# A change to a kernel

A Trainium2 kernel in raw Bass. Each change is traced through the code before it is run; then its result is given, and at the end why.

## The inputs

From the reference program:

~~~python
D_MODEL = 1024
BATCH = 1
SEQ = 256
DEPTH = 1
DEC_BATCH = 8
DEC_SEQ = 16
PAST_LEN = 512
CHUNK = 64
DK_A = 128
DV_A = 128
H_A = (D_MODEL // 2) // DV_A
QK_A = H_A * DK_A
V_A = H_A * DV_A
QKV_A = 2 * QK_A + V_A
CONV_W = 4
N_B = 64
H_B = (D_MODEL // 2) // N_B
D_B = H_B * N_B
W_LORA = 64
A_LORA = 64
G_LORA = 128
SHIFT_W = 3 * D_B + W_LORA + A_LORA + G_LORA
OFF_ALPHA = QKV_A
OFF_BETA = OFF_ALPHA + H_A
OFF_Z = OFF_BETA + H_A
OFF_RWKV = OFF_Z + V_A
OFF_MERGE = OFF_RWKV + SHIFT_W
IN_W = OFF_MERGE + 2 * D_MODEL
N_EXPERTS = 64
TOP_K = 8
N_GROUPS = 8
TOPK_GROUPS = 4
D_EXPERT = 256
D_SHARED = 256
ROUTED_SCALE = 2.5
DN_ALPHA = (2 * DEPTH) ** 0.25
DN_BETA = (8 * DEPTH) ** -0.25
LN_EPS = 1e-5
GN_EPS = 64e-5
RMS_EPS = 1e-6
kernel_name = 'hybrid_gdn_rwkv7_moe_stream_step'
~~~

The reference program's inputs, by name, type and shape:

~~~text
x_prompt: float32 [1, 256, 1024]
x_sample: float32 [8, 16, 1024]
c_prompt: float32 [1, 1024]
c_sample: float32 [8, 1024]
state_gdn_conv: float32 [1, 8, 3, 1536]
state_gdn: float32 [1, 8, 4, 128, 128]
state_rwkv_shift: float32 [1, 8, 1, 1792]
state_rwkv: float32 [1, 8, 8, 64, 64]
w_ada: float32 [1, 1024, 6144]
b_ada: float32 [1, 6144]
w_in: float32 [1, 1024, 5896]
conv_w: float32 [1, 4, 1536]
a_log: float32 [1, 4]
dt_bias: float32 [1, 4]
gdn_norm_w: float32 [1, 128]
mu_shift: float32 [1, 1792]
w0: float32 [1, 512]
w2: float32 [1, 64, 512]
a0: float32 [1, 512]
a2: float32 [1, 64, 512]
g2: float32 [1, 128, 512]
k_k: float32 [1, 512]
k_a: float32 [1, 512]
r_k: float32 [1, 8, 64]
lnx_g: float32 [1, 512]
lnx_b: float32 [1, 512]
p_a: float32 [1, 512, 1024]
p_b: float32 [1, 512, 1024]
w_o: float32 [1, 1024, 1024]
ln1_g: float32 [1, 1024]
ln1_b: float32 [1, 1024]
router_w: float32 [1, 1024, 64]
router_bias: float32 [1, 64]
we_gate: float32 [1, 64, 1024, 256]
we_up: float32 [1, 64, 1024, 256]
we_down: float32 [1, 64, 256, 1024]
ws_gate: float32 [1, 1024, 256]
ws_up: float32 [1, 1024, 256]
ws_down: float32 [1, 256, 1024]
ln2_g: float32 [1, 1024]
ln2_b: float32 [1, 1024]
~~~

## The kernel

This version passes the check below. Parts that the changes do not touch are left out, as marked.

~~~python
import concourse.bass as bass
from concourse import mybir
from contextlib import ExitStack
F32 = mybir.dt.float32
I32 = mybir.dt.int32
ALU = mybir.AluOpType
ACT = mybir.ActivationFunctionType
AX = mybir.AxisListType
P = 128
D = 1024
KC = D // P
SEQ = 256
NSEQ, LS = 8, 16
TILES = 3
T = TILES * P
HA = 4
HB, NB = 8, 64
PAIRS = HB // 2
DB = HB * NB
QKV = 3 * HA * P
QB = QKV // P
SHIFT_W = 3 * DB + 64 + 64 + 128
RB = SHIFT_W // P
OFF_ALPHA = QKV
OFF_Z = QKV + 2 * HA
OFF_RWKV = OFF_Z + HA * P
OFF_MERGE = OFF_RWKV + SHIFT_W
NE, NG, TG, DE = 64, 8, 4, 256
GE = NE // NG
ROUTED_SCALE = 2.5
DN_ALPHA = 2 ** 0.25
LN_EPS, GN_EPS, RMS_EPS, L2_EPS = 1e-5, 64e-5, 1e-6, 1e-6
EXP_NEG_HALF = 0.6065306597126334
QW = 3 + SEQ + NSEQ * (LS + 3)
RW = 1 + SEQ + NSEQ * (LS + 1)
ORDER = [2, 0, 1]
LEVELS = [4, 7, 7]
INV0 = [0, 12, 33]
RING = 3
BIG = 1e30
NOWHERE = 65536
N_ACT = 8
ROUND = 6
C_ADA, C_CONV, C_MU, C_W0, C_A0, C_KK, C_KA, C_RK = 0, 48, 96, 110, 114, 118, 122, 126
def hybrid_kernel(nc, x_prompt, x_sample, c_prompt, c_sample, state_gdn_conv, state_gdn,
# ... lines 46 to 51 left out
    with ctx:
        def sb(name, shape):
            return ctx.enter_context(nc.sbuf_tensor(name, shape, F32))
        sems = {}
        def S(name):
            if name not in sems:
                sems[name] = ctx.enter_context(nc.semaphore(name))
            return sems[name]
        class Steps:
            def __init__(self, eng, own):
                self.eng, self.own, self.n = eng, own, {}
            def do(self, ins, name=None, hold=True):
                name = name or self.own
                self.n[name] = self.n.get(name, 0) + 1
                ins.then_inc(S(name), 1)
                if hold:
                    self.eng.wait_ge(S(name), self.n[name])
        def flat(t, n, off=0):
            names = "abcd"[:len(t.shape) - 1]
            ap = t[tuple([slice(None)] * len(t.shape))]
            if len(names) > 1:
                ap = ap.rearrange(f"p {' '.join(names)} -> p ({' '.join(names)})")
            return ap[:, off:off + n]
# ... lines 75 to 80 left out
        seq_cols = sb("seq_cols", [P, NSEQ, P])
# ... lines 82 to 87 left out
        gnw = sb("gnw", [P, P])
# ... lines 89 to 94 left out
        rwp = sb("rwp", [P, RB, RW])
        zs = sb("zs", [P, TILES, DB])
# ... lines 97 to 105 left out
        F1, F3 = F13[:, 0], F13[:, 1]
        c_mid = sb("c_mid", [P, PAIRS, 2])
        e_mid = sb("e_mid", [P, PAIRS, 2])
# ... lines 109 to 111 left out
        NT = sb("NT", [P, 512])
        aT = sb("aT", [P, 512])
        MT = sb("MT", [P, HB, 512])
        inv = sb("inv", [P, 4, 3, 512])
        X, XT, T1, NL = inv[:, 0], inv[:, 1], inv[:, 2], inv[:, 3]
# ... lines 117 to 119 left out
        Zb = states[:, 512:1024]
# ... lines 121 to 123 left out
        stat = sb("stat", [P, 3, 16])
        slot_ids = ctx.enter_context(nc.sbuf_tensor("slot_ids", [P, ROUND, 2], I32))
        slot_gate = sb("slot_gate", [P, ROUND])
        most = ctx.enter_context(nc.sbuf_tensor("most", [P, 1], I32))
        tok_id = sb("tok_id", [P, TILES, 2])
        h_rows = nc.dram_tensor("h_rows", [T, D], F32).ap()
        y_rows = nc.dram_tensor("y_rows", [T * N_ACT, D], F32).ap()
# ... lines 131 to 148 left out
        DT = flat(xs, 512)
        Vt, R, vn, Kd, Ot = [flat(xs, 512, 512 * i) for i in range(1, 6)]
        gb = Ot
        vt, F3t, F4t, Zp, W1n, sp = [flat(xs, 512, 512 * i) for i in range(6)]
        Ss = flat(ring, 4096).rearrange("p (s h v) -> p s h v", s=NSEQ, h=HA)
        Zs = flat(ring, 4096, 4096).rearrange("p (s b v) -> p s b v", s=NSEQ, b=PAIRS)
        Zraw = flat(ring, 4096, 8192).rearrange("p (s b v) -> p s b v", s=NSEQ, b=PAIRS)
        sm = flat(ring, 4096, 8192).rearrange("p (a w s c) -> p a w s c", a=2, w=2, s=NSEQ)
        zout = flat(MT, 512)
        head_rows = NT[0:8, :]
# ... lines 159 to 163 left out
        mg_w = [flat(ring, 2048, 16 * T + 2048 * i).rearrange("p (k n) -> p k n", k=KC) for i in range(3)]
        pab = [flat(t, 4096).rearrange("p (k n) -> p k n", k=4) for t in (rwp, qkv)]
        w_o_sb = [flat(ring, 4096, 8192).rearrange("p (k n) -> p k n", k=KC),
                  flat(rwp, 4096).rearrange("p (k n) -> p k n", k=KC)]
        merged = flat(MT, 8 * T).rearrange("p (b t) -> p b t", b=8)
        mtmp = flat(MT, 2 * T, 8 * T).rearrange("p (a t) -> p a t", a=2)
        ga_tok = [t.rearrange("p (k n) -> p k n", k=2) for t in (flat(ring, 2 * D, 16 * T), flat(rwp, 2 * D))]
        ln_rows = flat(qkv, 4096).rearrange("p (a n) -> p a n", a=4)
        rw_sb = flat(rwp, 512, 4096).rearrange("p (a n) -> p a n", a=KC)
        r_bias = flat(rwp, NE, 4608)
        lt = flat(MT, 1024)
        wd_ring = flat(inv, 6144).rearrange("p (a k n) -> p a k n", a=3, k=2)
        h2_tok = flat(MT, 3 * D).rearrange("p (t n) -> p t n", t=3)
        xt = flat(MT, 2 * D).rearrange("p (a n) -> p a n", a=2)
        hgT = flat(MT, 2 * D, 2 * D).rearrange("p (a k c) -> p a k c", a=2, k=KC)
        obuf = [flat(zs, D), flat(gate, D)]
        sil = flat(zs, 2 * DE, D).rearrange("p (a n) -> p a n", a=2)
        act_t = flat(gate, 2 * DE, D).rearrange("p (a n) -> p a n", a=2)
        actT = flat(rwp, 2 * DE, 4672).rearrange("p (a n) -> p a n", a=2)
        onehot = flat(qkv, 2 * TILES * P, 4096).rearrange("p (a t c) -> p a t c", a=2, t=TILES)
        slot_rows = flat(states, TILES * NE * 3).rearrange("p (t e c) -> p t e c", t=TILES, c=3)
# ... lines 185 to 192 left out
        bank = [ctx.enter_context(nc.psum_tensor(f"bank{i}", [P, 512], F32)) for i in range(8)]
        def rw_bank(h):
            return bank[[6, 7, 4, 5][h % 4]]
        MG_STEPS = {(1, "kv"): [7], (1, "av"): [2, 3], (1, "ry"): [6, 7, 2],
                    (2, "g"): [0], (2, "kq"): [1], (2, "kv"): [7], (2, "av"): [2, 3], (2, "ry"): [6, 7, 2]}
        MG_END, mg_n = [0, 1], 0
        for key, banks in MG_STEPS.items():
            MG_STEPS[key] = [(mg_n + i, bk) for i, bk in enumerate(banks)]
            mg_n += len(banks)
        MG_END = [(mg_n + i, bk) for i, bk in enumerate(MG_END)]
        GA_STEPS = [(which, kind, j) for which in range(2) for kind in range(2) for j in range(2)]
        def ga_bank(i):
            return [0, 1, 2, 3, 2, 3, 2, 3][i]
        def level_half(ap, l, odd):
            return ap.rearrange("p (b two x) -> p b two x", two=2, x=1 << l)[:, :, odd, :]
        def upd_bank(h, j):
            return (6 if h % 2 == 0 else 2) + j
        def seqs(ap, n=LS):
            return ap.rearrange("p (s t) -> p s t", s=NSEQ)
        def tok(t):
            return slice(t * P, (t + 1) * P)
        def col(c):
            return par[:, c:c + 1]
# ... lines 216 to 218 left out
        RING_IN = [(OFF_RWKV, 512), (OFF_RWKV + 512, 512), (OFF_RWKV + 1024, 512), (OFF_RWKV + 1536, 256),
                   (OFF_Z, 512), (0, 512), (512, 512), (1024, 512)]
        N_ADA = 12
        RING_BASE = [len(range(i, N_ADA + len(RING_IN), RING)) for i in range(RING)]
        RING_MG = [RING_BASE[i] + len(range(i, 8, 3)) for i in range(RING)]
        RING_END = [RING_MG[0] + 2, RING_MG[1] + 1, RING_MG[2] + 1]
        NP_Z, NP_QKV, NP_MG, NP_END = RB, RB + 3, RB + QB + 3, RB + QB + 3 + 16
        def rounds(eng, task, n_task):
            full = (n_task - 3) // ROUND
            for u in range(ROUND):
                task(0, u)
            with eng.Fori(1, full) as i:
                for u in range(ROUND):
                    task(i, u)
            for n in range(full * ROUND, n_task):
                task(n // ROUND, n % ROUND)
        def expert_of(pre, i, u):
            return i * ROUND + u if pre == "a" else i * (ROUND // 2) + u // 2
        def first_slot(pre, u):
            return 0 if pre == "a" else P * (1 + u % 2)
        def weight_slot(pre, u):
            return (u + 1) % 3 if pre == "a" else u % 3
        def done(pre, name, k=0):
            shared = {"gu": 32, "wd": 16}.get(name, 0) if k == 0 else 0
            if pre == "a":
                return shared
            if name in ("xg", "sc"):
                return 16 * NE // 2
            if name in ("gu", "wd"):
                return shared + {"gu": 32, "wd": 16}[name] * sum(weight_slot("a", n) == k for n in range(NE))
            return NE
# ... lines 250 to 254 left out
            def fill(ap, value):
                st.do(pool.memset(ap, value))
            def where(ap, pattern, base, cm, op=ALU.is_ge, other=0.0):
                st.do(pool.affine_select(out=ap, in_=ap, compare_op=op, fill=other, base=base,
                                         pattern=pattern, channel_multiplier=cm))
            def diagonal(ap, lead, n, width):
                where(ap, lead + [[-width, n], [0, width]], 0, 1)
                where(ap, lead + [[width, n], [0, width]], width - 1, -1)
# ... lines 263 to 336 left out
            def mark():
                pool.sem_inc(S("dma_go"))
            def routed(pre, n_task):
                def gather(i, u):
                    pool.wait_ge(S("r_ids"), i * ROUND + u + 1 + done(pre, "ids"))
                    if not (isinstance(i, int) and i * ROUND + u < 2):
                        pool.wait_ge(S("r_turn"), i * ROUND + u - 1 + done(pre, "turn"))
                    mark()
                    pool.indirect_dma_start(xt[:, u % 2, :], None, h_rows,
                                            bass.IndirectOffsetOnAxis(slot_ids[:, u % ROUND, 0:1], 0),
                                            bounds_check=T - 1, oob_is_err=False
                                            ).then_inc(S(f"r_xg{u % 2}"), 16)
                def scatter(i, u):
                    pool.wait_ge(S("r_oA"), i * ROUND + u + 1 + done(pre, "oA"))
                    pool.wait_ge(S("r_oD"), i * ROUND + u + 1 + done(pre, "oD"))
                    mark()
                    pool.indirect_dma_start(y_rows, bass.IndirectOffsetOnAxis(slot_ids[:, u % ROUND, 1:2], 0),
                                            obuf[u % 2], None, bounds_check=N_ACT * T - 1, oob_is_err=False
                                            ).then_inc(S(f"r_sc{u % 2}"), 16)
                def task(i, u):
                    n = i * ROUND + u if isinstance(i, int) else None
                    if n is None or n + 3 < n_task:
                        gather(i, u + 3)
                    if n is None or n >= 1:
                        scatter(i, u - 1)
# ... lines 362 to 375 left out
        def _(sp_):
            def load(dst, src, name):
                sp_.dma_start(dst, src).then_inc(S(name), 16)
            load(c_sb[0:1, :], c_prompt, "c_in")
            load(c_sb[1:9, :], c_sample, "c_in")
# ... lines 381 to 421 left out
            sp_.wait_ge(S("out"), n_out)
            sp_.wait_ge(S("seq_ev"), HA)
            sp_.dma_start(gdn_s[0].rearrange("s h k v -> k s h v"), Ss).then_inc(S("out"), 16)
            sp_.wait_ge(S("z_ev"), 16)
# ... lines 426 to 431 left out
            for i in range(8):
                if i >= 3:
                    sp_.wait_ge(S("proj_mm"), NP_MG + 2 * (i - 3) + 2)
                load(mg_w[i % 3], w_in_v[:, :, OFF_MERGE + 256 * i:OFF_MERGE + 256 * (i + 1)], f"ring{i % 3}")
            sp_.wait_ge(S("branch_done"), 3)
            for i in range(2):
                sp_.wait_ge(S(f"ring{i}"), 16 * RING_MG[i])
# ... lines 439 to 459 left out
            def col_w(w):
                return w.rearrange("(k p) n -> p k n", p=P)
            def dyn(w, e):
                return w[0, bass.ds(e, 1)].rearrange("e (k p) n -> p (e k) n", p=P)
# ... lines 464 to 467 left out
            def routed(pre, n_task):
                def task(i, u):
# ... lines 470 to 473 left out
                    elif pre == "a" and n == 0:
                        sp_.wait_ge(S("x1"), 3)
                        sp_.wait_ge(S("gat_mm"), 8)
                    elif pre == "a" and n == 2:
# ... lines 478 to 508 left out
        def _(act):
            st = Steps(act, "act_chain")
            def load(dst, src, name):
                act.dma_start(dst, src).then_inc(S(name), 16)
            def f(out, in_, func, name=None, hold=True, **kw):
                st.do(act.activation(out, in_, func, **kw), name, hold)
            def lengths(n):
                act.wait_ge(S("len_mm"), n)
                f(len_rows, bank[n - 1][0:8, 0:T], ACT.Sqrt, "len_ev", hold=False, bias=L2_EPS)
            def root(ap, k):
                act.wait_ge(S("var_in"), k)
                f(ap, ap, ACT.Sqrt, "var_root", hold=False)
# ... lines 521 to 545 left out
            def projected(n):
                act.wait_ge(S("proj_mm"), n + 1)
                b = bank[4 + n % 4]
                row, pad = (rwp[:, n, :], 1) if n < RB else (qkv[:, n - NP_QKV, :], 3)
                f(row[:, pad:pad + SEQ], b[:, 0:SEQ], ACT.Copy, hold=False)
                f(row[:, pad + SEQ:].rearrange("p (s t) -> p s t", s=NSEQ)[:, :, pad:], seqs(b[:, SEQ:T]),
                  ACT.Copy, "proj_ev", hold=False)
            def conv_silu(j):
                act.wait_ge(S("conv_sum"), j + 1)
                f(qkv[:, j, 0:T], conv_acc[:, j % 2, :], ACT.Silu, "conv_silu", hold=False)
            def merge_gates(steps):
                for b, bk in steps:
                    act.wait_ge(S("proj_mm"), NP_MG + b + 1)
                    f(sg[:, b, :], bank[bk][:, 0:T], ACT.Sigmoid, "proj_ev", hold=False)
            def mg(q, key):
                merge_gates(MG_STEPS.get((q, key), []))
# ... lines 562 to 608 left out
            for q, t in enumerate(ORDER):
# ... lines 610 to 617 left out
                for l in range(1, LEVELS[q]):
                    for g in range(3):
                        n = INV0[q] + 3 * l + g
                        act.wait_ge(S("inv_t1"), n + 1)
                        if (q, l, g) == (0, 1, 2):
                            act.wait_ge(S("out"), 16 * 52)
                        f(T1[:, g], bank[g][:, :], ACT.Copy, "inv_t1e", hold=False)
                act.wait_ge(S("kv_t"), q + 1)
                f(Vt, bank[2][:, :], ACT.Copy, "vt_a", hold=False)
                mg(q, "kv")
                root(stat[:, 0, 0:4], 2 * q + 1)
                mg(q, "av")
                for i, dst in enumerate((vt, F3t, F4t)):
                    act.wait_ge(S("rt_t"), 3 * q + i + 1)
                    f(dst, bank[[7, 0, 1][i]][:, :], ACT.Copy, "rtok", hold=False)
                act.wait_ge(S("w1_mm"), q + 1)
                f(W1n, bank[2][:, :], ACT.Copy, "w1n", hold=False, scale=-1.0)
                act.wait_ge(S("sp_mm"), q + 1)
                f(sp, bank[3][:, :], ACT.Copy, "sp", hold=False)
                mg(q, "ry")
                root(stat[:, 1, 0:8], 2 * q + 2)
                if t == 2:
                    for i in range(8):
                        act.wait_ge(S("z_turned"), 8 + i + 1)
                        f(flat(ring, 512, 8192 + 512 * i), bank[i % 4][:, :], ACT.Copy, "z_ev", hold=False)
            act.wait_ge(S("z_turned"), 17)
            f(zout, bank[0][:, :], ACT.Copy, "z_ev", hold=False)
            merge_gates(MG_END)
            for i in range(4):
                act.wait_ge(S("ga_t"), i + 1)
                f(ga_rows[:, 512 * i:512 * i + 512], bank[[4, 5, 6, 4][i]][0:9, :], ACT.Copy, "ga_r", hold=False)
            act.wait_ge(S("merged"), 8)
            for i, (which, kind, j) in enumerate(GA_STEPS):
                act.wait_ge(S("gat_mm"), i + 1)
                f(ga_tok[which][:, kind, 512 * j:512 * j + 512], bank[ga_bank(i)][:, :], ACT.Copy, "gat_ev", hold=False)
            for t in range(3):
                root(stat[:, 1, 1:2], 7 + t)
            act.wait_ge(S("route_mm"), 1)
            f(rt[:, 0:3, :], bank[6][:, 0:3 * NE].rearrange("p (t e) -> p t e", t=3), ACT.Sigmoid, "scores", hold=False)
            for i in range(6):
                act.wait_ge(S("x_turned"), 12 + i + 1)
                f(h2_tok[:, i // 2, 512 * (i % 2):512 * (i % 2) + 512], bank[i][:, :], ACT.Copy, "h2_tok", hold=False)
            act.wait_ge(S("h2_tok"), 6)
            for t in range(3):
                load(h_rows[tok(t), :], h2_tok[:, t, :], "h_out")
            for j in range(3):
# ... lines 664 to 679 left out
                def turned(i, u):
                    act.wait_ge(S("r_turn"), i * ROUND + u + 1 + done(pre, "turn"))
                    act.activation(hgT[:, u % 2, 0:4, :].rearrange("p k c -> p (k c)"), bank[0][:, :], ACT.Copy
                                   ).then_inc(S("r_hgA"), 1)
                def out_half(i, u):
                    act.wait_ge(S("r_dn_mm"), i * ROUND + u + 1 + done(pre, "dn_mm"))
                    if not (isinstance(i, int) and i * ROUND + u < 2):
                        act.wait_ge(S(f"r_sc{u % 2}"), i * 48 + 16 * ((u - 2) // 2 + 1) + done(pre, "sc", u % 2))
                    act.activation(obuf[u % 2][:, 0:512], bank[4][:, :], ACT.Copy).then_inc(S("r_oA"), 1)
                def task(i, u):
                    n = i * ROUND + u if isinstance(i, int) else None
                    if n is None or n + 1 < n_task:
                        turned(i, u + 1)
                    act.wait_ge(S("r_gu_mm"), i * ROUND + u + 1 + done(pre, "gu_mm"))
                    act.activation(sil[:, u % 2, :], bank[[2, 3, 7][u % 3]][:, 0:DE], ACT.Silu
                                   ).then_inc(S("r_silu"), 1)
                    if n is None or n >= 1:
                        out_half(i, u - 1)
                    act.wait_ge(S("r_ta"), i * ROUND + u + 1 + done(pre, "ta"))
                    act.activation(actT[:, u % 2, :], bank[[2, 3, 7][u % 3]][:, 0:2 * P], ACT.Copy
                                   ).then_inc(S("r_actT"), 1)
# ... lines 701 to 712 left out
        def _(dve):
            st = Steps(dve, "dve_chain")
            V = nc.vector
            def tt(out, a, b, op, name=None, hold=True):
                st.do(V.tensor_tensor(out, a, b, op), name, hold)
            def ts(out, a, s1, s2, op0, op1=None, name=None, hold=True):
                if op1 is None:
                    st.do(V.tensor_scalar(out, a, s1, None, op0), name, hold)
                else:
                    st.do(V.tensor_scalar(out, a, s1, s2, op0, op1), name, hold)
            def stt(out, a, s, b, op0, op1, name=None, hold=True):
                st.do(V.scalar_tensor_tensor(out=out, in0=a, scalar=s, in1=b, op0=op0, op1=op1), name, hold)
            def cp(out, a, name=None, hold=True):
                st.do(V.tensor_copy(out, a), name, hold)
            def rsum(out, a, name=None):
                st.do(V.tensor_reduce(out, a, AX.X, ALU.add), name)
            def over(ap, n):
                return ap.unsqueeze(2).broadcast_to([P, ap.shape[1], n])
            def inv_root(ap, scale, eps, k):
                ts(ap, ap, scale, eps, ALU.mult, ALU.add, "var_in")
                dve.wait_ge(S("var_root"), k)
                st.do(V.reciprocal(ap, ap))
# ... lines 735 to 748 left out
            for b in (8, 16, 32, 40):
                ts(modT[:, b:b + 8, :], modT[:, b:b + 8, :], 1.0, None, ALU.add)
            def modulate(before, shift, scale, banks):
                for i in range(6):
                    t, k0 = i // 2, 4 * (i % 2)
                    dve.wait_ge(S("x_turned"), before + i + 1)
                    src = bank[banks[i]][:, :].rearrange("p (k t) -> p k t", k=4)
                    out = hT[:, k0:k0 + 4, tok(t)]
                    sc, sh = modT[:, scale + k0:scale + k0 + 4, :], modT[:, shift + k0:shift + k0 + 4, :]
                    if t < 2:
                        tt(out, src, over(sc[:, :, 0], P), ALU.mult)
                        tt(out, out, over(sh[:, :, 0], P), ALU.add, "hT")
                    else:
                        for k in range(4):
                            o = seqs(out[:, k, :])
                            tt(o, seqs(src[:, k, :]), over(sc[:, k, 1:9], LS), ALU.mult)
                            tt(o, o, over(sh[:, k, 1:9], LS), ALU.add, "hT" if k == 3 else None)
# ... lines 766 to 853 left out
            for q, t in enumerate(ORDER):
# ... lines 855 to 899 left out
                if t == 2:
                    for h in range(HA):
                        if h >= 2:
                            dve.wait_ge(S("seq_mm"), h - 1)
                        for w in range(2):
                            src = qkv[:, 4 * (1 - w) + h, tok(2)]
# ... lines 906 to 915 left out
                dve.wait_ge(S("yr_mm"), q + 1)
                tt(vn.rearrange(four, h=4), bank[4][:, :].rearrange(four, h=4), over(beta[:, t, :], P), ALU.mult, "vn")
                dve.wait_ge(S("av_mm"), q + 1)
                tt(Ot, Ot, bank[5][:, :], ALU.add)
                if t < 2:
                    for h in range(4):
                        stt(Sg[:, tok(h)], Sg[:, tok(h)], eg[:, 8 + 8 * h:9 + 8 * h], bank[6][:, tok(h)],
                            ALU.mult, ALU.add)
                else:
                    def by_seq(h):
                        if h >= 2:
                            dve.wait_ge(S("seq_upd"), h - 1)
                        tt(sm[:, h % 2, 0], vn[:, tok(h)].unsqueeze(1).broadcast_to([P, NSEQ, P]),
                           over(seq_rows[:, :], P), ALU.mult, "seq_rhs", hold=False)
                    by_seq(0)
                    for h in range(4):
                        if h < 3:
                            by_seq(h + 1)
                        tt(Ss[:, :, h, :], Ss[:, :, h, :], over(eg[:, 8 + 8 * h:16 + 8 * h], P), ALU.mult)
                        dve.wait_ge(S("seq_upd"), h + 1)
                        for j in range(2):
                            sl = Ss[:, 4 * j:4 * j + 4, h, :]
                            tt(sl, sl, bank[upd_bank(h, j)][:, :].rearrange("p (s v) -> p s v", s=4), ALU.add,
                               "seq_ev" if j else None, hold=False)
                tt(R, Ot, Ot, ALU.mult)
                rsum(stat[:, 0, 0:4], R.rearrange(four, h=4))
                inv_root(stat[:, 0, 0:4], 1.0 / P, RMS_EPS, 2 * q + 1)
                tt(Ot.rearrange(four, h=4), Ot.rearrange(four, h=4), over(stat[:, 0, 0:4], P), ALU.mult)
                tt(Ot.rearrange(four, h=4), Ot.rearrange(four, h=4),
                   gnw[:, :].unsqueeze(1).broadcast_to([P, 4, P]), ALU.mult)
                tt(zs[:, t, :], zs[:, t, :], Ot, ALU.mult, "gdn_done")
                if t < 2:
                    tt(Zp.rearrange(four, h=4), Zb[:, :].rearrange(four, h=4), over(e_mid[:, :, t], P), ALU.mult, "zp")
                else:
                    for b in range(PAIRS):
                        if b >= 2:
                            dve.wait_ge(S("seq_mm"), HA + b - 1)
                        for w, src in enumerate((F1[:, b, tok(2)], rwp[:, b, tok(2)])):
                            tt(sm[:, b % 2, w], src.unsqueeze(1).broadcast_to([P, NSEQ, P]), seq_cols[:, :, :],
                               ALU.mult, "seq_in" if w else None, hold=False)
                dve.wait_ge(S("ry_mm"), q + 1)
                Y, Y2 = T1[:, 0], T1[:, 1]
                cp(Y, bank[4][:, :])
                if t < 2:
                    tt(Zb[:, :].rearrange(four, h=4), bank[5][:, :].rearrange(four, h=4),
                       blk64[:, :].unsqueeze(1).broadcast_to([P, 4, P]), ALU.mult)
                    tt(Zb[:, :], Zb[:, :], Zp, ALU.add)
                    tt(Zb[:, :].rearrange(four, h=4), Zb[:, :].rearrange(four, h=4), over(e_tot[:, :, t], P),
                       ALU.mult)
                else:
                    tt(Y, Y, bank[0][:, :], ALU.add)
                    def pair_by_seq(b):
                        if b >= 2:
                            dve.wait_ge(S("seq_upd"), HA + b - 1)
                        for w, src in enumerate((sp, vt)):
                            tt(sm[:, b % 2, w], src[:, tok(b)].unsqueeze(1).broadcast_to([P, NSEQ, P]),
                               over(seq_rows[:, :], P), ALU.mult, "seq_rhs" if w else None, hold=False)
                    upd = flat(inv, 1024).rearrange("p (s v) -> p s v", s=NSEQ)
                    pair_by_seq(0)
                    for b in range(PAIRS):
                        if b < PAIRS - 1:
                            pair_by_seq(b + 1)
                        dve.wait_ge(S("seq_upd"), HA + b + 1)
                        for j in range(2):
                            tt(upd[:, 4 * j:4 * j + 4, :],
                               bank[upd_bank(b, j)][:, :].rearrange("p (s v) -> p s v", s=4),
                               blk64[:, :].unsqueeze(1).broadcast_to([P, 4, P]), ALU.mult)
                        tt(upd, upd, Zs[:, :, b, :], ALU.add)
                        tt(Zs[:, :, b, :], upd, over(e_seq[:, b, :], P), ALU.mult, "seq_ev")
# ... lines 985 to 998 left out
                dve.wait_ge(S("gate_ev"), 3)
                tt(gate[:, t, :], gate[:, t, :], Y, ALU.mult, "branch_done")
            for i in range(6):
                dve.wait_ge(S("y_t"), i + 1)
# ... lines 1003 to 1011 left out
            def layernorm(t, src_banks, which, name):
                kind = int(t == 2)
                for j in range(2):
                    half = slice(512 * j, 512 * j + 512)
                    tt(lt[:, half], src_banks[j], ga_tok[which][:, kind, 512 * j:512 * j + 512],
                       ALU.mult)
                    stt(xs[:, t, half], xs[:, t, half], DN_ALPHA, lt[:, half], ALU.mult, ALU.add)
                    st.do(V.bn_stats(stat[:, 0, 6 * j:6 * j + 6], xs[:, t, half]))
                st.do(V.bn_aggr(stat[:, 1, 0:2], stat[:, 0, 0:12]))
                inv_root(stat[:, 1, 1:2], 1.0, LN_EPS, 7 + 3 * which + t)
                ts(xs[:, t, :], xs[:, t, :], stat[:, 1, 0:1], stat[:, 1, 1:2], ALU.subtract, ALU.mult)
                tt(xs[:, t, :], xs[:, t, :], ln_rows[:, 2 * which, :], ALU.mult)
                tt(xs[:, t, :], xs[:, t, :], ln_rows[:, 2 * which + 1, :], ALU.add, name)
            dve.wait_ge(S("gat_ev"), 8)
            dve.wait_ge(S("ln_in"), 16 * 6)
            dve.wait_ge(S("x_in"), 64)
            for t in range(TILES):
                dve.wait_ge(S("wo_mm"), 2 * t + 2)
                if t == 0:
                    dve.wait_ge(S("wo_mm"), 6)
                layernorm(t, [bank[[4, 5, 6, 7, 0, 1][2 * t + j]][:, :] for j in range(2)], 0, "x1")
            modulate(6, 24, 32, [2, 3, 4, 5, 6, 7])
            dve.wait_ge(S("scores"), 1)
            cp(count_up, bank[7][:, P:2 * P])
            for t in range(TILES):
                ts(tok_id[:, t, 0:1], bank[7][:, 0:1], float(P * t - NOWHERE), None, ALU.add)
                ts(tok_id[:, t, 1:2], bank[7][:, 0:1], float(N_ACT), float(N_ACT * P * t - 1 - NOWHERE),
                   ALU.mult, ALU.add, "tok_id")
            for t in range(TILES):
# ... lines 1041 to 1051 left out
                tt(choice.rearrange("p (g e) -> p g e", g=NG), choice.rearrange("p (g e) -> p g e", g=NG),
                   over(gsel, GE), ALU.add)
                st.do(V.max(g8[:, 16:24], choice))
                st.do(V.match_replace(tmp, g8[:, 16:24], choice, -2.0 * BIG))
# ... lines 1056 to 1072 left out
                def spread(i, u):
                    e = expert_of(pre, i, u)
                    for t in range(TILES):
                        last = V.tensor_scalar(onehot[:, u % 2, t, :], count_up, float(first_slot(pre, u)),
                                               pos[:, t, bass.ds(e, 1)], ALU.add, ALU.is_equal)
                    last.then_inc(S("r_hot"), 1)
                def ids(i, u):
                    dve.wait_ge(S("r_ids_mm"), i * ROUND + u + 1 + done(pre, "ids_mm"))
                    V.tensor_copy(slot_gate[:, u % ROUND:u % ROUND + 1], bank[6][:, 2:3])
                    V.tensor_scalar(slot_ids[:, u % ROUND, :], bank[6][:, 0:2], float(NOWHERE), None, ALU.add
                                    ).then_inc(S("r_ids"), 1)
                def turned(i, u):
                    dve.wait_ge(S("r_turn"), i * ROUND + u + 1 + done(pre, "turn"))
                    V.tensor_copy(hgT[:, u % 2, 4:8, :].rearrange("p k c -> p (k c)"), bank[1][:, :]
                                  ).then_inc(S("r_hgD"), 1)
                def out_half(i, u):
                    dve.wait_ge(S("r_dn_mm"), i * ROUND + u + 1 + done(pre, "dn_mm"))
                    if not (isinstance(i, int) and i * ROUND + u < 2):
                        dve.wait_ge(S(f"r_sc{u % 2}"), i * 48 + 16 * ((u - 2) // 2 + 1) + done(pre, "sc", u % 2))
                    V.tensor_copy(obuf[u % 2][:, 512:1024], bank[5][:, :]).then_inc(S("r_oD"), 1)
# ... lines 1093 to 1129 left out
        def _(pe):
            st = Steps(pe, "pe_chain")
            mm, tr = nc.tensor.matmul, nc.tensor.transpose
            def sig(ins, name):
                st.do(ins, name, hold=False)
            pe.wait_ge(S("pool_chain"), n_ident[0])
            pe.wait_ge(S("c_silu"), 1)
            for k in range(KC):
                last = tr(bank[1][:, 9 * k:9 * k + 9], c_sb[:, tok(k)], ident[0:9, 0:9])
            sig(last, "start_t")
            def turn_x(banks, name):
                for i in range(6):
                    t, k0 = i // 2, 4 * (i % 2)
                    for k in range(4):
                        last = tr(bank[banks[i]][:, tok(k)], xs[:, t, (k0 + k) * P:(k0 + k + 1) * P], ident[:, :])
                    sig(last, name)
            pe.wait_ge(S("start_ev"), 1)
            with pe.Fori(0, N_ADA // RING) as i:
                for u in range(RING):
                    pe.wait_ge(S(f"ring{u}"), i * 16 + 16)
                    for k in range(KC):
                        last = mm(bank[[3, 4, 6][u]][32 * (k % 4):32 * (k % 4) + 9, :], cT[:, k, :],
                                  ring[:, u, k, :], start=(k < 4), stop=(k >= 4))
# ... lines 1153 to 1173 left out
            def ring_wait(n):
                u = n % RING
                ring_n[u] += 1
                pe.wait_ge(S(f"ring{u}"), 16 * ring_n[u])
                return u
            pe.wait_ge(S("hT"), 6)
            def project(n, u, c):
                if n >= 4:
                    pe.wait_ge(S("proj_ev"), n - 3)
                for k in range(KC):
                    last = mm(bank[4 + n % 4][:, 0:T], ring[:, u, k, tok(c)], hT[:, k, :],
                              start=(k == 0), stop=(k == KC - 1))
                sig(last, "proj_mm")
            def project_ring(j, blocks):
                u = (N_ADA + j) % RING
                if blocks[0] == 0:
                    ring_wait(N_ADA + j)
                first = sum(w // P for _, w in RING_IN[:4]) + 3 + 4 * (j - 5) if j > 4 else 4 * j
                for c in blocks:
                    project(first + c, u, c)
# ... lines 1194 to 1276 left out
            def merge_gates(steps):
                for b, bk in steps:
                    i = b // 2
                    if b % 2 == 0:
                        pe.wait_ge(S(f"ring{i % 3}"), 16 * (RING_BASE[i % 3] + i // 3 + 1))
                    for k in range(KC):
                        last = mm(bank[bk][:, 0:T], mg_w[i % 3][:, k, tok(b % 2)], hT[:, k, :],
                                  start=(k == 0), stop=(k == KC - 1))
                    sig(last, "proj_mm")
                    mg_done[0] = NP_MG + b + 1
            def mg(q, key):
                merge_gates(MG_STEPS.get((q, key), []))
            def mg_left():
                if mg_done[0]:
                    pe.wait_ge(S("proj_ev"), mg_done[0])
            for q, t in enumerate(ORDER):
                kind = int(t == 2)
                if q:
                    pe.wait_ge(S("branch_done"), q)
                mg_left()
                q_ = [qkv[:, h, tok(t)] for h in range(4)]
# ... lines 1298 to 1359 left out
                else:
                    for h in range(4):
                        pe.wait_ge(S("seq_in"), h + 1)
                        for w in range(2):
                            for s in range(NSEQ):
# ... lines 1365 to 1384 left out
                if t == 2:
                    for h in range(4):
                        pe.wait_ge(S("seq_rhs"), h + 1)
                        if h >= 2:
                            pe.wait_ge(S("seq_ev"), h - 1)
                        for j in range(2):
                            last = mm(bank[upd_bank(h, j)][:, :], Kd[:, tok(h)],
                                      sm[:, h % 2, 0, 4 * j:4 * j + 4, :].rearrange("p s v -> p (s v)"),
                                      start=True, stop=True)
                        sig(last, "seq_upd")
                mg(q, "av")
                pe.wait_ge(S("gdn_done"), q + 1)
                mg_left()
                for i, src in enumerate((rwp[:, 8:12, :], F3, rwp[:, 4:8, :])):
                    for b in range(PAIRS):
                        last = tr(bank[[7, 0, 1][i]][:, tok(b)], src[:, b, tok(t)], ident[:, :])
                    sig(last, "rt_t")
                pe.wait_ge(S("rtok"), 3 * q + 3)
                def head_cols(h):
                    return slice(NB * h, NB * h + NB)
                xt_h = [XT[:, 1 + h // 4][:, tok(h % 4)] for h in range(HB)]
                if t < 2:
                    pe.wait_ge(S("zp"), q)
                for b in range(PAIRS):
                    if t < 2:
                        mm(bank[2][:, tok(b)], F1[:, b, tok(t)], Zp[:, tok(b)], start=True, stop=False)
                    else:
                        pe.wait_ge(S("seq_in"), HA + b + 1)
                        for s in range(NSEQ):
                            mm(bank[0][:, tok(b)], sm[:, b % 2, 1, s, :], Zs[:, s, b, :],
                               start=(s == 0), stop=(s == NSEQ - 1))
                        for s in range(NSEQ):
                            last = mm(bank[2][:, tok(b)], sm[:, b % 2, 0, s, :], Zs[:, s, b, :],
                                      start=(s == 0), stop=False)
                        sig(last, "seq_mm")
                    for h in (2 * b, 2 * b + 1):
                        last = mm(bank[2][:, head_cols(h)], MT[:, h, 2 * P:3 * P], vt[:, head_cols(h)],
# ... lines 1422 to 1432 left out
                for b in range(PAIRS):
                    if t < 2:
                        mm(bank[4][:, tok(b)], rwp[:, b, tok(t)], Zp[:, tok(b)], start=True, stop=False)
                    for h in (2 * b, 2 * b + 1):
                        hc = head_cols(h)
# ... lines 1438 to 1442 left out
                if t == 2:
                    for b in range(PAIRS):
                        pe.wait_ge(S("seq_rhs"), HA + b + 1)
                        if b >= 2:
                            pe.wait_ge(S("seq_ev"), HA + b - 1)
                        for j in range(2):
                            for w, tk in enumerate((F3t, F4t)):
                                last = mm(bank[upd_bank(b, j)][:, :], tk[:, tok(b)],
                                          sm[:, b % 2, w, 4 * j:4 * j + 4, :].rearrange("p s v -> p (s v)"),
                                          start=(w == 0), stop=(w == 1))
                        sig(last, "seq_upd")
                    pe.wait_ge(S("seq_ev"), HA + PAIRS)
                    pe.wait_ge(S("branch_done"), 1)
                    for i in range(8):
                        if i >= 4:
                            pe.wait_ge(S("z_ev"), 8 + i - 3)
                        for b in range(PAIRS):
                            last = tr(bank[i % 4][:, tok(b)], Zs[:, i, b, :], ident[:, :])
                        sig(last, "z_turned")
                    pe.wait_ge(S("z_ev"), 16)
            pe.wait_ge(S("branch_done"), 3)
            mg_left()
            for b in range(PAIRS):
                last = tr(bank[0][:, tok(b)], Zb[:, tok(b)], ident[:, :])
            sig(last, "z_turned")
            for i in range(6):
                if i >= 3:
                    pe.wait_ge(S("yT"), i - 2)
                src = (zs if i < 3 else gate)[:, i % 3, :]
                for b in range(4):
                    last = tr(bank[[7, 2, 3][i % 3]][:, tok(b)], src[:, tok(b)], ident[:, :])
                sig(last, "y_t")
            pe.wait_ge(S("z_ev"), 17)
# ... lines 1476 to 1486 left out
            def by_p(w, c, bk):
                for k in range(4):
                    last = mm(bank[bk][:, 0:T], pab[w][:, k, tok(c)], yT[:, w, k, :], start=(k == 0), stop=(k == 3))
                sig(last, "pb_mm" if w else "pa_mm")
# ... lines 1491 to 1501 left out
            def spread(i):
                which, kind, j = GA_STEPS[i]
                if i >= 6:
                    pe.wait_ge(S("gat_ev"), i - 1)
                sig(mm(bank[ga_bank(i)][:, :], req_rows[:, kind, :], ga_rows[:, 512 * (2 * which + j):][:, 0:512],
                       start=True, stop=True), "gat_mm")
# ... lines 1508 to 1511 left out
            for t in range(3):
                if t == 2:
                    pe.wait_ge(S("gat_ev"), 4)
                for i in range(2):
                    for k in range(KC):
                        last = mm(bank[[4, 5, 6, 7, 0, 1][2 * t + i]][:, :], merged[:, k, tok(t)], w_o_sb[i][:, k, :],
                                  start=(k == 0), stop=(k == KC - 1))
                    sig(last, "wo_mm")
            for i in range(4, 8):
                spread(i)
            pe.wait_ge(S("gat_ev"), 8)
            pe.wait_ge(S("x1"), 3)
            turn_x([2, 3, 4, 5, 6, 7], "x_turned")
            pe.wait_ge(S("hT"), 12)
            for t in range(3):
                for k in range(KC):
                    last = mm(bank[6][:, NE * t:NE * t + NE], hT[:, k, tok(t)], rw_sb[:, k, :],
                              start=(k == 0), stop=(k == KC - 1))
            mm(bank[7][:, 0:1], masks[:, 0, 0, :], ones[:, 0:1], start=True, stop=True)
            last = mm(bank[7][:, P:2 * P], ones[:, :], masks[:, 0, 0, :], start=True, stop=True)
            sig(last, "route_mm")
            for i in range(6):
                for k in range(4):
                    last = tr(bank[i][:, tok(k)], hT[:, 4 * (i % 2) + k, tok(i // 2)], ident[:, :])
                sig(last, "x_turned")
            def s_gate_up(j):
                for k in range(KC):
                    last = mm(bank[6 + j % 2][:, :], hT[:, k, tok(j)], ring[:, 0, k, :],
                              start=(k == 0), stop=(k == KC - 1))
                sig(last, "sgu_mm")
            def s_turn(j):
                pe.wait_ge(S("s_act"), j + 1)
                for k in range(2):
                    last = tr(bank[6 + j % 2][:, tok(k)], act_t[:, j % 2, tok(k)], ident[:, :])
                sig(last, "s_turn")
            def s_down(j):
                pe.wait_ge(S("s_actT"), j + 1)
                for i in range(2):
                    for k in range(2):
                        last = mm(bank[2 * (1 + j % 2) + i][:, :], actT[:, j % 2, tok(k)],
                                  wd_ring[:, 0, k, 512 * i:512 * i + 512], start=(k == 0), stop=(k == 1))
                sig(last, "sdn_mm")
# ... lines 1554 to 1579 left out
                def turn_in(i, u):
                    pe.wait_ge(S(f"r_xg{u % 2}"), i * 48 + 16 * (u // 2 + 1) + done(pre, "xg", u % 2))
                    if not (isinstance(i, int) and i * ROUND + u < 1):
                        pe.wait_ge(S("r_hgA"), i * ROUND + u + done(pre, "hgA"))
                        pe.wait_ge(S("r_hgD"), i * ROUND + u + done(pre, "hgD"))
                    for k in range(KC):
                        last = tr(bank[k // 4][:, tok(k % 4)], xt[:, u % 2, tok(k)], ident[:, :])
                    last.then_inc(S("r_turn"), 1)
                def find(i, u):
                    e = expert_of(pre, i, u)
                    pe.wait_ge(S("r_hot"), i * ROUND + u + 1 + done(pre, "hot"))
                    if not (isinstance(i, int) and i * ROUND + u < 1):
                        pe.wait_ge(S("r_ids"), i * ROUND + u + done(pre, "ids"))
                    for t in range(TILES):
                        last = mm(bank[6][:, 0:3], onehot[:, u % 2, t, :],
                                  slot_rows[:, t, bass.ds(e, 1), :].rearrange("p e c -> p (e c)"),
                                  start=(t == 0), stop=(t == TILES - 1))
                    last.then_inc(S("r_ids_mm"), 1)
                def down(i, u):
                    slot = weight_slot(pre, u)
                    pe.wait_ge(S("r_actT"), i * ROUND + u + 1 + done(pre, "actT"))
                    pe.wait_ge(S(f"r_wd{slot}"), i * 32 + 16 * (u // 3 + 1) + done(pre, "wd", slot))
                    if not (isinstance(i, int) and i * ROUND + u < 1):
                        pe.wait_ge(S("r_oA"), i * ROUND + u + done(pre, "oA"))
                        pe.wait_ge(S("r_oD"), i * ROUND + u + done(pre, "oD"))
                    for j in range(2):
                        for k in range(2):
                            last = mm(bank[4 + j][:, :], actT[:, u % 2, tok(k)],
                                      wd_ring[:, slot, k, 512 * j:512 * j + 512], start=(k == 0), stop=(k == 1))
                    last.then_inc(S("r_dn_mm"), 1)
# ... lines 1610 to 1641 left out
_INS = ['x_prompt', 'x_sample', 'c_prompt', 'c_sample', 'state_gdn_conv', 'state_gdn', 'state_rwkv_shift',
# ... lines 1643 to 1645 left out
_OUTS = [(1, SEQ, D), (NSEQ, LS, D), (1, 1, 3, QKV), (1, 1, HA, P, P), (1, 1, 1, SHIFT_W), (1, 1, HB, NB, NB),
         (1, NSEQ, 3, QKV), (1, NSEQ, HA, P, P), (1, NSEQ, 1, SHIFT_W), (1, NSEQ, HB, NB, NB)]
def kernel(**inputs):
# ... lines 1649 to 1653 left out
    for name in _INS:
        a = _np.ascontiguousarray(inputs[name])
        arrays[f"in_{name}_dram"] = a
        args.append(nc.dram_tensor(f"in_{name}_dram", a.shape, mybir.dt.from_np(a.dtype), kind="ExternalInput").ap())
    for i, shape in enumerate(_OUTS):
        args.append(nc.dram_tensor(f"out_{i}_dram", shape, F32, kind="ExternalOutput").ap())
# ... lines 1660 to 1663 left out
~~~

## The check

Each version is built for the chip and then run in the instruction-level simulator with its race detector on. The run must end, and the outputs must be finite and agree with the reference within bounds. A version can fail by a data race, a semaphore race, a deadlock, NaN or inf, wrong values, a read of memory that it has not written, or a refusal by the build. The simulator fills memory that was never written with NaN and refuses most reads of bytes that still belong to an earlier tile.

## Change 1, to the kernel above

~~~diff
--- before.py
+++ after.py
@@ -171,7 +171,7 @@
         ln_rows = flat(qkv, 4096).rearrange("p (a n) -> p a n", a=4)
         rw_sb = flat(rwp, 512, 4096).rearrange("p (a n) -> p a n", a=KC)
         r_bias = flat(rwp, NE, 4608)
-        lt = flat(MT, 1024)
+        lt = flat(zs, 1024)
         wd_ring = flat(inv, 6144).rearrange("p (a k n) -> p a k n", a=3, k=2)
         h2_tok = flat(MT, 3 * D).rearrange("p (t n) -> p t n", t=3)
         xt = flat(MT, 2 * D).rearrange("p (a n) -> p a n", a=2)
@@ -633,11 +633,15 @@
                 act.wait_ge(S("w1_mm"), q + 1)
                 f(W1n, bank[2][:, :], ACT.Copy, "w1n", hold=False, scale=-1.0)
                 act.wait_ge(S("sp_mm"), q + 1)
+                act.wait_ge(S("gdn_done"), q + 1)
                 f(sp, bank[3][:, :], ACT.Copy, "sp", hold=False)
                 mg(q, "ry")
-                root(stat[:, 1, 0:8], 2 * q + 2)
-                if t == 2:
+                if t < 2:
+                    root(stat[:, 1, 0:8], 2 * q + 2)
+                else:
                     for i in range(8):
+                        if i == 4:
+                            root(stat[:, 1, 0:8], 2 * q + 2)
                         act.wait_ge(S("z_turned"), 8 + i + 1)
                         f(flat(ring, 512, 8192 + 512 * i), bank[i % 4][:, :], ACT.Copy, "z_ev", hold=False)
             act.wait_ge(S("z_turned"), 17)
@@ -648,10 +652,12 @@
                 f(ga_rows[:, 512 * i:512 * i + 512], bank[[4, 5, 6, 4][i]][0:9, :], ACT.Copy, "ga_r", hold=False)
             act.wait_ge(S("merged"), 8)
             for i, (which, kind, j) in enumerate(GA_STEPS):
+                if i == 4:
+                    root(stat[:, 1, 1:2], 7)
+                    root(stat[:, 1, 1:2], 8)
                 act.wait_ge(S("gat_mm"), i + 1)
                 f(ga_tok[which][:, kind, 512 * j:512 * j + 512], bank[ga_bank(i)][:, :], ACT.Copy, "gat_ev", hold=False)
-            for t in range(3):
-                root(stat[:, 1, 1:2], 7 + t)
+            root(stat[:, 1, 1:2], 9)
             act.wait_ge(S("route_mm"), 1)
             f(rt[:, 0:3, :], bank[6][:, 0:3 * NE].rearrange("p (t e) -> p t e", t=3), ACT.Sigmoid, "scores", hold=False)
             for i in range(6):
@@ -937,22 +943,28 @@
                             sl = Ss[:, 4 * j:4 * j + 4, h, :]
                             tt(sl, sl, bank[upd_bank(h, j)][:, :].rearrange("p (s v) -> p s v", s=4), ALU.add,
                                "seq_ev" if j else None, hold=False)
-                tt(R, Ot, Ot, ALU.mult)
-                rsum(stat[:, 0, 0:4], R.rearrange(four, h=4))
+                if t < 2:
+                    tt(Zp.rearrange(four, h=4), Zb[:, :].rearrange(four, h=4), over(e_mid[:, :, t], P), ALU.mult, "zp")
+                else:
+                    def pair_in(b):
+                        if b >= 2:
+                            dve.wait_ge(S("seq_mm"), HA + b - 1)
+                        for w, src in enumerate((F1[:, b, tok(2)], rwp[:, b, tok(2)])):
+                            tt(sm[:, b % 2, w], src.unsqueeze(1).broadcast_to([P, NSEQ, P]), seq_cols[:, :, :],
+                               ALU.mult, "seq_in" if w else None, hold=False)
+                    pair_in(0)
+                    pair_in(1)
+                O2 = T1[:, 2]
+                tt(O2, Ot, Ot, ALU.mult)
+                rsum(stat[:, 0, 0:4], O2.rearrange(four, h=4))
                 inv_root(stat[:, 0, 0:4], 1.0 / P, RMS_EPS, 2 * q + 1)
                 tt(Ot.rearrange(four, h=4), Ot.rearrange(four, h=4), over(stat[:, 0, 0:4], P), ALU.mult)
                 tt(Ot.rearrange(four, h=4), Ot.rearrange(four, h=4),
                    gnw[:, :].unsqueeze(1).broadcast_to([P, 4, P]), ALU.mult)
                 tt(zs[:, t, :], zs[:, t, :], Ot, ALU.mult, "gdn_done")
-                if t < 2:
-                    tt(Zp.rearrange(four, h=4), Zb[:, :].rearrange(four, h=4), over(e_mid[:, :, t], P), ALU.mult, "zp")
-                else:
-                    for b in range(PAIRS):
-                        if b >= 2:
-                            dve.wait_ge(S("seq_mm"), HA + b - 1)
-                        for w, src in enumerate((F1[:, b, tok(2)], rwp[:, b, tok(2)])):
-                            tt(sm[:, b % 2, w], src.unsqueeze(1).broadcast_to([P, NSEQ, P]), seq_cols[:, :, :],
-                               ALU.mult, "seq_in" if w else None, hold=False)
+                if t == 2:
+                    pair_in(2)
+                    pair_in(3)
                 dve.wait_ge(S("ry_mm"), q + 1)
                 Y, Y2 = T1[:, 0], T1[:, 1]
                 cp(Y, bank[4][:, :])
@@ -1022,13 +1034,11 @@
                 ts(xs[:, t, :], xs[:, t, :], stat[:, 1, 0:1], stat[:, 1, 1:2], ALU.subtract, ALU.mult)
                 tt(xs[:, t, :], xs[:, t, :], ln_rows[:, 2 * which, :], ALU.mult)
                 tt(xs[:, t, :], xs[:, t, :], ln_rows[:, 2 * which + 1, :], ALU.add, name)
-            dve.wait_ge(S("gat_ev"), 8)
+            dve.wait_ge(S("gat_ev"), 4)
             dve.wait_ge(S("ln_in"), 16 * 6)
             dve.wait_ge(S("x_in"), 64)
             for t in range(TILES):
                 dve.wait_ge(S("wo_mm"), 2 * t + 2)
-                if t == 0:
-                    dve.wait_ge(S("wo_mm"), 6)
                 layernorm(t, [bank[[4, 5, 6, 7, 0, 1][2 * t + j]][:, :] for j in range(2)], 0, "x1")
             modulate(6, 24, 32, [2, 3, 4, 5, 6, 7])
             dve.wait_ge(S("scores"), 1)
@@ -1137,9 +1147,11 @@
             for k in range(KC):
                 last = tr(bank[1][:, 9 * k:9 * k + 9], c_sb[:, tok(k)], ident[0:9, 0:9])
             sig(last, "start_t")
-            def turn_x(banks, name):
+            def turn_x(banks, name, ready=None):
                 for i in range(6):
                     t, k0 = i // 2, 4 * (i % 2)
+                    if ready and k0 == 0:
+                        pe.wait_ge(S(ready), t + 1)
                     for k in range(4):
                         last = tr(bank[banks[i]][:, tok(k)], xs[:, t, (k0 + k) * P:(k0 + k + 1) * P], ident[:, :])
                     sig(last, name)
@@ -1393,8 +1405,9 @@
                                       start=True, stop=True)
                         sig(last, "seq_upd")
                 mg(q, "av")
-                pe.wait_ge(S("gdn_done"), q + 1)
                 mg_left()
+                if t == 2:
+                    pe.wait_ge(S("seq_ev"), HA)
                 for i, src in enumerate((rwp[:, 8:12, :], F3, rwp[:, 4:8, :])):
                     for b in range(PAIRS):
                         last = tr(bank[[7, 0, 1][i]][:, tok(b)], src[:, b, tok(t)], ident[:, :])
@@ -1452,7 +1465,6 @@
                                           start=(w == 0), stop=(w == 1))
                         sig(last, "seq_upd")
                     pe.wait_ge(S("seq_ev"), HA + PAIRS)
-                    pe.wait_ge(S("branch_done"), 1)
                     for i in range(8):
                         if i >= 4:
                             pe.wait_ge(S("z_ev"), 8 + i - 3)
@@ -1520,8 +1532,7 @@
             for i in range(4, 8):
                 spread(i)
             pe.wait_ge(S("gat_ev"), 8)
-            pe.wait_ge(S("x1"), 3)
-            turn_x([2, 3, 4, 5, 6, 7], "x_turned")
+            turn_x([2, 3, 4, 5, 6, 7], "x_turned", "x1")
             pe.wait_ge(S("hT"), 12)
             for t in range(3):
                 for k in range(KC):
~~~

### Trace

1. Hunks in order.
- `lt` moves from MT columns 0..1023 to zs columns 0..1023.
- ACT waits `gdn_done` q+1 before writing `sp`. For t == 2 the second root moves between z turns 3 and 4.
- ACT takes roots 7 and 8 before gate step 4, and root 9 after the steps.
- DVE writes Zp, or `pair_in(0)` and `pair_in(1)`, before the gdn norm. Squares go to `T1[:, 2]` instead of R, and `pair_in(2)`, `pair_in(3)` follow `gdn_done`.
- DVE layernorm waits `gat_ev` 4 instead of 8, and the `wo_mm` 6 wait goes.
- PE `turn_x` gains a per-tile `x1` wait.
- PE drops `gdn_done` before `rt_t` and adds `seq_ev` HA for t == 2.
- PE drops `branch_done` 1 before the z turns.

2. xs aliases by 512-column slot: 0 DT/vt, 1 Vt/F3t, 2 R/F4t, 3 vn/Zp, 4 Kd/W1n, 5 Ot/sp. Without `gdn_done`, PE can transpose and ACT can write slots 0, 1, 2 while DVE is still in the norm. Does DVE touch those slots there? The old squares used R. The new `tt(O2, Ot, Ot, ALU.mult)` and `rsum` on O2 leave slot 2 alone. The printed DVE lines from the vn multiply to `gdn_done` use only vn, Ot, Sg, Ss, sm, zs and T1. The vn product is behind PE's av work, so earlier DVE accesses to DT, Vt and R are behind it too.

3. Slot 5: ACT writes `sp` while DVE scales Ot? `act.wait_ge(S("gdn_done"), q + 1)` stands before the copy, and `gdn_done` is incremented by the last reader of Ot. Closed. Slot 4: W1n is written after `w1_mm`. PE reads Kd in `seq_upd` before that, and the Trainium skill (TensorE page) states that matmuls complete in program order.

4. Slot 3: Zp overwrites vn earlier than before. For t < 2, PE reads vn for banks 5 and 6. DVE has waited `av_mm` q+1 and has read bank 6 into Sg by then, so both products are done. For t == 2 there is no Zp write, so `by_seq` still finds vn intact.

5. Bank reuse for t < 2. `rt_t` writes banks 7, 0, 1. DVE in this window reads 4, 5, 6, and `mg_left()` waits for the ACT reads of merge-gate banks. Next PE writes 2, 3, then 4 and 5, and the "ry" gates use 6, 7, 2. Could a gate matmul hit bank 6 under the Sg read? PE has `pe.wait_ge(S("zp"), q)` before the w1 matmuls. At q=1 that is the first zp, at q=2 the second. Zp now follows all four Sg operations and the bank 5 read, each held by its chain semaphore. Wherever the "ry" gates sit after w1, banks 5 and 6 are free.

6. Banks for t == 2, q=0. `upd_bank`: h=0 and 2 use 6, 7; h=1 and 3 use 2, 3. `rt_t` first writes bank 7, which DVE reads at h=2. The new `seq_ev` HA wait (4) covers h=0..3 and the earlier bank 5 read. Bank 0 for the pair products comes after `rtok` 3. No gate entries exist at q=0.

7. sm slots: `pair_in(0)` rewrites slot 0 (both w), last used by h=2; `pair_in(1)` rewrites slot 1, used by h=3. DVE waited `seq_upd` 4 in the loop. `pair_in(2)` waits `seq_mm` 5 and `pair_in(3)` waits 6.
Does that circle close? PE's `seq_mm` 5 needs `rtok` 3. ACT copies these after root 1, whose `var_in` 1 DVE issues before `pair_in(2)`. Then `gdn_done` 1 is also issued before `pair_in(2)`, so the sp wait cannot block it. No cycle. Increments of `seq_in` stay in order 5, 6, 7, 8.

8. `T1[:, 2]`: the inverse's third group writes it in ACT and PE reads it. By `av_mm`, PE's inverse matmuls are complete, and their ACT inputs with them. `Y, Y2` are `T1[:, 0]` and `T1[:, 1]`, disjoint. The next ACT write to group 2 is in the next q, after PE's `branch_done` wait. The inverse lines of PE and DVE are left out, though the solved inverse feeds vn.

9. z turns without `branch_done` 1. They write banks 0..3. DVE reads bank 4 and bank 0 into Y before the pair loop, and banks 6, 7, 2, 3 within it; `seq_ev` HA+PAIRS = 8 covers them all. Left-out lines 985 to 998 finish Y; no printed line puts data for them in banks 0..3. ACT writes ring 8192 on, which is sm: its last matmul readers precede the z turns on PE.
ACT: turns i=0..3 give `z_ev` 9..12, then root 2 waits `var_in` 2. PE at i=4 waits `z_ev` 9, at i=7 `z_ev` 12. DVE needs no z turn to reach `var_in` 2. Last turn gives 16. The order completes.

10. Layernorm start. DVE waits `gat_ev` 4: GA_STEPS 0..3 are which=0, both kinds and halves, so `ga_tok[0]` is whole. At `wo_mm` 2, PE may still read merged (MT columns 0..3071) for t=1, 2; the moved `lt` no longer overlaps it. zs was last read by the `y_t` transposes, and DVE waited `y_t` 6. Banks 4, 5 are read while PE writes 6, 7, 0, 1: distinct.
`ga_tok[1]` shares rwp with `w_o_sb[1]`. Steps 4..7 are issued after every wo matmul, so their ACT writes follow those reads.

11. Roots. ACT after step 3 waits `var_in` 7 and 8, which need `wo_mm` 2 and 4. PE's t=2 needs `gat_ev` 4, already posted; spread 4 and 5 use banks 2, 3, evacuated by then. Spread 6 waits `gat_ev` 5, given after root 8; spread 7 waits 6. DVE at t=2 needs `wo_mm` 6, independent of those. Root 9 then follows `gat_ev` 8. The indices 7+0, 7+1, 7+2 match `var_root`.

12. `turn_x` with "x1": banks 2, 3 at x1 ≥ 1 after `gat_ev` 8; banks 4, 5 at x1 ≥ 2, read by tile 0; banks 6, 7 at x1 ≥ 3, read by tile 1. xs rows read are finished rows. Banks 0, 1 of tile 2 are not written until later. The later use of `ga_tok[1]` by DVE is ordered through PE's `gat_ev` 8 and `x_turned`. The first `turn_x` call has ready=None.

13. `lt` in the last layernorm shares zs with `obuf[0]`, which scatters read; sil begins at column 1024, clear of it. The final caller and its waits are left out. Reloading y rows would need the scatters complete, but no printed line shows this. The ga_rows location is also unprinted; its 2048 columns cannot fit in zs, which has 1536.

14. Weighing: no printed access is left unordered and no wait circle appears. The riskiest new access is PE's reuse of banks 5 and 6 without `gdn_done`, closed by `pe.wait_ge(S("zp"), q)` and, for t == 2, `pe.wait_ge(S("seq_ev"), HA)`. The residual doubt is in the left-out tail of Y and the last layernorm. The forecast is that the version passes.

Verdict before the run: it passes the check (chance of passing: 77 in 100).

### Result

The version passed the check.

## Why change 1 passed

A near version failed with a data race:

~~~text
PsumBankConflict: PSUM bank conflict (core 0): DVE READ(bank7) and the earlier PE WRITE(bank7) both use PSUM bank 7, partitions 0-31, and nothing orders them: the earlier instruction is PE instruction #771 and engine DVE is only synchronized with PE instructions through #765.
Prior Instruction I-5840 :  PE Matmult out=[dt.float32@bank7_set+384:[[512, 128], [1, 128]]] in=[dt.float32@ident_set:[[128, 128], [1, 128]], dt.float32@rwp_set+4579:[[5502, 128], [1, 128]]] start_tensor_calc=True stop_tensor_calc=True is_transpose=True tile_size=(128, 128) tile_position=(0, 0)  update:S[rt_t]++1
[cut]
~~~

From that version to this one:

~~~diff
--- before.py
+++ after.py
@@ -634,4 +634,5 @@
                 f(W1n, bank[2][:, :], ACT.Copy, "w1n", hold=False, scale=-1.0)
                 act.wait_ge(S("sp_mm"), q + 1)
+                act.wait_ge(S("gdn_done"), q + 1)
                 f(sp, bank[3][:, :], ACT.Copy, "sp", hold=False)
                 mg(q, "ry")
@@ -946,5 +947,5 @@
                     tt(Zp.rearrange(four, h=4), Zb[:, :].rearrange(four, h=4), over(e_mid[:, :, t], P), ALU.mult, "zp")
                 else:
-                    for b in range(PAIRS):
+                    def pair_in(b):
                         if b >= 2:
                             dve.wait_ge(S("seq_mm"), HA + b - 1)
@@ -952,4 +953,6 @@
                             tt(sm[:, b % 2, w], src.unsqueeze(1).broadcast_to([P, NSEQ, P]), seq_cols[:, :, :],
                                ALU.mult, "seq_in" if w else None, hold=False)
+                    pair_in(0)
+                    pair_in(1)
                 O2 = T1[:, 2]
                 tt(O2, Ot, Ot, ALU.mult)
@@ -960,4 +963,7 @@
                    gnw[:, :].unsqueeze(1).broadcast_to([P, 4, P]), ALU.mult)
                 tt(zs[:, t, :], zs[:, t, :], Ot, ALU.mult, "gdn_done")
+                if t == 2:
+                    pair_in(2)
+                    pair_in(3)
                 dve.wait_ge(S("ry_mm"), q + 1)
                 Y, Y2 = T1[:, 0], T1[:, 1]
@@ -1401,4 +1407,6 @@
                 mg(q, "av")
                 mg_left()
+                if t == 2:
+                    pe.wait_ge(S("seq_ev"), HA)
                 for i, src in enumerate((rwp[:, 8:12, :], F3, rwp[:, 4:8, :])):
                     for b in range(PAIRS):
~~~

The weakest place is PE's `rt_t` transposes at t == 2, q = 0, once `pe.wait_ge(S("gdn_done"), q + 1)` is gone. They begin in bank 7. `upd_bank(h, j)` gives bank 7 for h = 0 and 2 at j = 1, and DVE reads it when it adds the update to `Ss`. `mg_left()` does not order this: q = 0 has no gate entries. The passing version adds `pe.wait_ge(S("seq_ev"), HA)`. DVE posts the fourth `seq_ev` after its h = 3 adds, so the bank 7 reads are done.

The near version lacks that wait. Its message names a DVE read of bank 7 against PE #771, which updates `rt_t`. The source `rwp_set+4579` is 11·393 + 256, block 11 at token tile 2, and output offset 384 is b = 3. The DVE read is likely the h = 2, j = 1 add: DVE was synchronized through PE #765, likely the last h = 2 update matmul. In the kernel before the change, the `gdn_done` wait gave this order.

The message gives the checker's rule: two engines on one bank and partitions must be ordered. The PSUM page says that on the chip an overlap raises `PSUM_COLLISION` and can corrupt data; not run there.

The trace in hindsight. The forecast was right. Step 6 decided it: it names bank 7, h = 2 and the `seq_ev` wait of 4. Step 2 is false in "use only vn, Ot, Sg, Ss, sm, zs and T1": the printed DVE lines there also use `Zb`, `Zp`, `F1`, `rwp`, `eg`, `stat`, `gnw`, `beta`, `seq_rows`, `seq_cols` and `e_mid`. Of these only `Zp` is printed as a view of xs, in slot 3, so no printed line there touches slots 0, 1 and 2. Step 14 is true in that the `seq_ev` wait also covers banks 5 and 6, but it leaves out bank 7, the first bank that `rt_t` reuses at t == 2 and the one in the message. Steps 5, 8, 9 and 13 rested partly on left-out lines: placement of the "ry" gates, the inverse, the tail of Y, the last layernorm. The pass settles those doubts for the simulator only.

To carry over. When a wait before PE writes is removed because its named buffer no longer needs it, list the PSUM banks those writes reuse and find, for each tile case, another wait that follows the other engine's last read.
